# A change to a kernel

A Trainium2 kernel in Tile. Each change is traced through the code before it is run; then its result is given, and at the end why.

## The inputs

From the reference program:

~~~python
D_MODEL = 1024
BATCH = 1
SEQ = 512
DEPTH = 2
CHUNK = 64
Q_BLOCK = 128
EPS = 1e-6
ROPE_THETA = 10000.0
SB_HEAD_DIM = 64
SB_WIDTH = D_MODEL // 2
SB_HEADS = SB_WIDTH // SB_HEAD_DIM
DF_HEAD_DIM = 64
DF_WIDTH = D_MODEL - SB_WIDTH
DF_HEADS = DF_WIDTH // (2 * DF_HEAD_DIM)
MIX_WIDTH = SB_WIDTH + DF_WIDTH
PROJ_WIDTH = 3 * SB_WIDTH + 3 * DF_WIDTH
D_FF = 4 * D_MODEL
kernel_name = "hybrid_stickbreak_diffattn_sqrelu"
_drawn_inputs = setup_inputs
def setup_inputs(seed: int = 0) -> dict:
    key = jax.random.key(seed)
    ks = jax.random.split(key, 14)
    f32 = jnp.float32
    out_scale = (2.0 * DEPTH) ** -0.5
    x = jax.random.normal(ks[0], (BATCH, SEQ, D_MODEL), f32)
    w_in = jax.random.normal(ks[1], (DEPTH, D_MODEL, PROJ_WIDTH), f32) * D_MODEL ** -0.5
    w_o = jax.random.normal(ks[2], (DEPTH, MIX_WIDTH, D_MODEL), f32) * (MIX_WIDTH ** -0.5) * out_scale
    attn_norm = 1.0 + 0.02 * jax.random.normal(ks[3], (DEPTH, D_MODEL), f32)
    subln_norm = 1.0 + 0.02 * jax.random.normal(ks[4], (DEPTH, 2 * DF_HEAD_DIM), f32)
    lam_q1 = 0.1 * jax.random.normal(ks[5], (DEPTH, DF_HEAD_DIM), f32)
    lam_k1 = 0.1 * jax.random.normal(ks[6], (DEPTH, DF_HEAD_DIM), f32)
    lam_q2 = 0.1 * jax.random.normal(ks[7], (DEPTH, DF_HEAD_DIM), f32)
    lam_k2 = 0.1 * jax.random.normal(ks[8], (DEPTH, DF_HEAD_DIM), f32)
    mlp_norm = 1.0 + 0.02 * jax.random.normal(ks[9], (DEPTH, D_MODEL), f32)
    w_ff1 = jax.random.normal(ks[10], (DEPTH, D_MODEL, D_FF), f32) * D_MODEL ** -0.5
    w_ff2 = jax.random.normal(ks[11], (DEPTH, D_FF, D_MODEL), f32) * (D_FF ** -0.5) * out_scale
    final_norm = 1.0 + 0.02 * jax.random.normal(ks[12], (D_MODEL,), f32)
    return {"x": x, "w_in": w_in, "w_o": w_o, "attn_norm": attn_norm,
            "subln_norm": subln_norm, "lam_q1": lam_q1, "lam_k1": lam_k1,
            "lam_q2": lam_q2, "lam_k2": lam_k2, "mlp_norm": mlp_norm,
            "w_ff1": w_ff1, "w_ff2": w_ff2, "final_norm": final_norm}
def setup_inputs(seed=0):
    import zlib
    import numpy as np
    out = dict(_drawn_inputs(seed))
    spreads = {}
    factors = {'attn_norm': 4.3, 'subln_norm': 8.0, 'mlp_norm': 3.566, 'final_norm': 2.888}
    for name, (base, spread) in spreads.items():
        noise = np.random.default_rng([zlib.crc32(name.encode()), seed]).standard_normal(out[name].shape)
        drawn = base * np.exp(spread * noise) if base else spread * noise
        out[name] = __import__('jax').numpy.asarray(drawn.astype(out[name].dtype))
    for name, factor in factors.items():
        out[name] = (out[name] * factor).astype(out[name].dtype)
    return out
~~~

## The kernel

This version passes the check below. Parts that the changes do not touch are left out, as marked.

~~~python
import math
from contextlib import ExitStack
import concourse.bass as bass
import concourse.tile as tile
from concourse import mybir
from concourse.masks import make_identity
from concourse._compat import with_exitstack
F32 = mybir.dt.float32
F32R = mybir.dt.float32r
BF16 = mybir.dt.bfloat16
AF = mybir.ActivationFunctionType
ALU = mybir.AluOpType
AX = mybir.AxisListType
PSUM = bass.MemoryType.PSUM
P = 128
S = 512
D = 1024
L = 2
FF = 4096
KC = D // P
FC = FF // P
GROUPS = 4
GP = FC // GROUPS // 2
EPS = 1e-6
SCALE = 0.125
NEG = -1.0e30
MMC = 0.000422
ORDER = ("d0", "w0", "d1", "d2", "d3", "s0", "u0", "s1", "s2", "s3", "u2")
LAG2, LAG3, KSB = 2, 3, 8
MTB = 1
TB = 6
WARM = 8
RA, RB = (24, 26), (32, 31)
MAN = ()
APART = (("s", 0, 1), ("s", 3, 0), ("s", 3, 1))
_CTX = {}
ASIDE, PAD = 16, 64
BACK, SWAP, HALF, FINE = "back", "swap", "half", "fine"
FIRST_TURNS = [(BACK, a, b) for a in (0, 16, 32, 48) for b in (0, 16, 32, 48)]
FIRST_TURNS += [(BACK, a, b) for a, b in (
    (8, 8), (8, 24), (24, 8), (24, 24), (40, 40), (56, 56), (0, 8), (8, 16), (16, 8), (0, 24), (24, 16))]
FIRST_TURNS += [(w, a, b) for w in (SWAP, HALF, FINE) for a, b in ((0, 0), (0, 16), (16, 16), (16, 32), (16, 0))]
SECOND_TURNS = ((None, 0, 0), (None, 16, 16), (None, 0, 16), (BACK, 0, 0), (BACK, 16, 16), (HALF, 0, 0), (SWAP, 0, 0), (None, 32, 32))
DLY_R, DLY_D, DLY_S, DLY_Q = 3.5, 10.2, 9.0, 6.0
TAIL, ATT, DENSE, CAP = 6.0, 53.0, 145.0, 0.1
FORMS = ("11", "x3", "x2", "21", "x1", "x4", "22")
FORMS2 = ("11", "x3", "21", "x2", "x1", "x4", "22")
SIDE = {"11": 0, "x4": 1, "21": 2, "x1": 3, "x3": 4, "x2": 5, "22": 6}
HOME = {"11": 0, "x1": 0, "x3": 1, "x2": 1, "x4": 1, "22": 2, "21": 2}
CHAIN = {"11": "X", "x2": "X", "x1": "X", "22": "X", "x3": "V", "x4": "V", "21": "Y"}
SUMS = {"11": (1, 0), "x3": (0, 1), "x2": (0, 0), "21": (1, 0), "x1": (0, 1), "x4": (0, 0), "22": (1, 1)}
QUADS = ("11", "12", "22", "21")
SBQ, SBK, SBV, DFQ, DFK, DFV = (i * 512 for i in range(6))
def _unit_list():
    units = []
    def qk(l, cq, ck, b):
        units.append(("p", l, cq + b * P))
        units.append(("p", l, ck + b * P))
    for l in range(L):
        for item in ORDER:
            b = int(item[1])
            if item[0] == "d":
                units.append(("x", l, b, 0))
                units.append(("x", l, b, 1))
            elif item[0] == "s":
                qk(l, SBQ, SBK, b)
            elif item[0] == "w":
                units.extend(("w", l, part) for part in range(4))
            else:
                units.extend(("v", l, SBV + b * P, half) for half in range(2))
        for half in (1, 0):
            for j in range(4):
                units.append(("o", l, half, j))
        for g in range(GROUPS):
            if g == 0:
                units.extend(("1", l, f) for f in range(2 * GP))
            else:
                units.extend(("s", l, g, j, form) for j in range(2) for form in FORMS)
            for form in FORMS2:
                for c in range(GP // 2):
                    units.append(("f", l, g, form, c))
    return units
_UNITS = _unit_list()
def _turn_of(u):
    l, g = u[1], u[2]
    if u[0] == "s":
        n = ((l * 3 + g - 1) * 2 + u[3]) * 7 + FORMS.index(u[4])
        return FIRST_TURNS[n // 2]
    return SECOND_TURNS[l * GROUPS + g]
_INDEX = {u: i for i, u in enumerate(_UNITS)}
_RING = [i for i, u in enumerate(_UNITS) if u[0] not in "fs"]
_SLOT = {u: n for n, u in enumerate(_RING)}
_QUAD = [(l, g, q, c) for l in range(L) for g in range(GROUPS) for c in range(GP // 2) for q in QUADS]
_FIRST = [(l, g, j, q) for l in range(L) for g in range(1, GROUPS) for j in range(2) for q in QUADS]
class _Weights:
    def __init__(self, nc, dram, rawp, splp):
        self.nc, self.dram, self.rawp = nc, dram, rawp
        self.loaded = self.split = self.used = self.turn = 0
        self.raw, self.tiles, self.home, self.then = {}, {}, {}, {}
        self.depth = 3
        self.limit = len(_RING) // L
        self.eager = False
        self.pools = [splp]
        self.owner = {}
        self.rest_of = {}
    def load(self, n):
        while self.loaded < min(n, self.limit):
            i = _RING[self.loaded]
            t = self.rawp.tile([P, 1024], F32, tag="raw", name=f"raw{i}")
            self.nc.sync.dma_start(t, self.dram[self.loaded])
            self.raw[i] = t
            self.loaded += 1
    def round(self, o, src):
        if self.eager:
            return self.nc.vector.tensor_copy(o, src)
        return self.nc.scalar.activation(o, src, AF.Copy)
    def split_part(self, i, a, b):
        nc = self.nc
        if i not in self.tiles and i in self.home:
            self.tiles[i] = self.home[i]
        if i not in self.tiles:
            k = self.spot(i)
            self.owner[k] = i
            self.turn = k + 1
            kind = _UNITS[i][0]
            a, b_ = (0, _turn_of(_UNITS[i])[2]) if kind in "fs" else (0, ASIDE) if kind == "v" else (0, 0)
            hi, lo = (
                self.pools[k // 2].tile([P, 1024 + PAD], F32R, tag=f"w{n}", name=f"w{n}{i}")[:, at : at + 1024]
                for n, at in (("hi", a), ("lo", b_)))
            self.tiles[i] = (hi, lo)
        hi, lo = self.tiles[i]
        raw = self.first if (i, b) == (0, P) else self.raw[i]
        h = self.round(hi[:, a:b], raw[:, a:b])
        self.last = h, nc.vector.tensor_tensor(
            out=lo[:, a:b], in0=raw[:, a:b], in1=hi[:, a:b].bitcast(F32), op=ALU.subtract)
    def spot(self, i):
        n = 2 * len(self.pools) if _UNITS[i][0] in "1fs" else 2
        return self.turn % n if self.turn < n else 0
    def do_split(self, n, ahead=None):
        while self.split < min(n, len(_UNITS)):
            i = self.split
            kind = _UNITS[i][0]
            if ahead is not None and i > ahead and self.owner.get(self.spot(i), -1) >= ahead:
                break
            if kind not in "fs":
                self.load(_SLOT[i] + 1)
            self.split_part(i, 0, 1024)
            self.rest_of[i] = self.last[1]
            self.split += 1
            if kind not in "fs":
                self.load(_SLOT[i] + self.depth)
            for fn in self.then.pop(i, ()):
                fn()
    def next(self, kind, alone=False):
        i = self.used
        assert _UNITS[i][0] in kind
        self.used += 1
        if i > 0 and not alone:
            self.do_split(i + 2 * len(self.pools), i)
        return self.tiles.pop(i)
@with_exitstack
def trunk(ctx, tc, opened, xT, w, w2, w1, gfin, lamv, cos, sin, out):
    nc = tc.nc
    cp = ctx.enter_context(tc.tile_pool(name="cp", bufs=1))
    wraw = ctx.enter_context(tc.tile_pool(name="wraw", bufs=3))
    wspl = ctx.enter_context(tc.tile_pool(name="wspl", bufs=2))
    ps = ctx.enter_context(tc.tile_pool(name="ps", bufs=2, space=PSUM))
    dp = ctx.enter_context(tc.tile_pool(name="dp", bufs=1, space=bass.MemoryType.DRAM))
    banks = {"t": 2, "mm": 2, "s": 3, "o": 1}
    turn = [0]
    ring = [0]
    def bank(tag, name):
        if tag == "any":
            tag = ("mm", "s", "s", "mm", "s")[turn[0] % 5]
            turn[0] += 1
        ring[0] += tag == "s"
        return ps.tile([P, 512], F32, tag=tag, name=name, bufs=banks[tag])
    if MAN:
        ctx.enter_context(tc.manual_schedule(engines={getattr(mybir.EngineType, e) for e in MAN}))
    W = _Weights(nc, w, wraw, wspl)
    cp.tile([P, 32], F32, tag="lead", name="lead")
    begin = cp.tile([P, 192], F32, tag="begin", name="begin")
    g_all, W.first = begin[:, 0:64], begin[:, 64:192]
    x = cp.tile([P, KC, S], F32, tag="x", name="x")
    h_hi = cp.tile([P, KC, S], F32R, tag="h_hi", name="h_hi")
    h_lo = cp.tile([P, KC, S], F32R, tag="h_lo", name="h_lo")
    norms = cp.tile([P, 2, S], F32, tag="norms", name="norms")
    ssq, rbc = norms[:, 0, :], norms[:, 1, :]
    waves = cp.tile([P, 2, S], F32, tag="waves", name="waves")
    cos_t, sin_t = waves[:, 0, :], waves[:, 1, :]
    edge = cp.tile([P, S], F32, tag="edge", name="edge")
    ident = edge[:, 384:512]
    small = cp.tile([P, 64], F32, tag="small", name="small")
    lam_sm = small[:, 0:4].rearrange("p (l m) -> p l m", l=L)
    lam_ex = small[:, 4:8].rearrange("p (l m) -> p l m", l=L)
    raws = [wraw.tile([P, 1024], F32, tag="raw", name=f"raw{i}") for i in range(2)]
    nc.scalar.dma_start(begin, opened)
    nc.scalar.dma_start(raws[0][:, P : 4 * P], w[0][:, P : 4 * P])
    for c in range(KC):
        nc.sync.dma_start(x[:, c, :], xT[c])
        if c % 2 == 0:
            for i in range(c < 4, 2):
                nc.sync.dma_start(raws[i][:, c * P : (c + 2) * P], w[i][:, c * P : (c + 2) * P])
    W.raw = dict(enumerate(raws))
    W.loaded = 2
    W.load(3)
    make_identity(nc, ident)
    mhalf = small[:, 8:12]
    nc.vector.memset(mhalf, -0.5)
    nc.gpsimd.memset(edge[:, 0:384], 0.0)
    prime = small[:, 12:13]
    nc.scalar.activation(prime, mhalf[:, 0:1], AF.Exp)
    zeros = edge.bitcast(BF16)
    pw = bank("t", "warm")
    for _ in range(WARM):
        nc.tensor.matmul(pw, zeros[:, 0:128], zeros[:, 128:640], start=True, stop=True)
    def gcol(which, l, c):
        i = {"attn": l * 8, "mlp": 16 + l * 8, "final": 32, "sub": 40 + l}[which] + c
        return g_all[:, i : i + 1]
    nlam = small[:, 16:18]
    gsub = small[:, 20:22]
    rcol = small[:, 24:28]
    ms = small[:, 28:32]
    mean = small[:, 32:36]
    r2 = small[:, 36:40]
    fin = small[:, 40:64]
    def split(hi, lo, src):
        a = nc.scalar.activation(hi, src, AF.Copy)
        nc.vector.tensor_tensor(out=lo, in0=src, in1=hi.bitcast(F32), op=ALU.subtract)
        return a
    def split_less(hi, lo, src):
        a = nc.scalar.activation(hi, src, AF.Copy, scale=-1.0)
        nc.vector.scalar_tensor_tensor(
            out=lo, in0=src, scalar=-1.0, in1=hi.bitcast(F32), op0=ALU.mult, op1=ALU.subtract)
        return a
    def make_h(c, g):
        a = nc.scalar.activation(h_hi[:, c, :], x[:, c, :], AF.Copy, scale=g)
        return a, nc.vector.scalar_tensor_tensor(
            out=h_lo[:, c, :], in0=x[:, c, :], scalar=g, in1=h_hi[:, c, :].bitcast(F32),
            op0=ALU.mult, op1=ALU.subtract)
    def add_sq(c, first, sqt, eng=nc.gpsimd):
        if first:
            return nc.scalar.activation(ssq, x[:, c, :], AF.Square), None
        sq = sqt("sq")
        s = nc.scalar.activation(sq, x[:, c, :], AF.Square)
        return s, eng.tensor_tensor(out=ssq, in0=ssq, in1=sq, op=ALU.add)
    def behind(a, b):
        tc.add_manual_dep(a.ins, b.ins.name, mybir.DependencyInfo(
            mybir.DependencyClass.NoSync, mybir.DependencyReason.DATA), reason="order")
    W.behind = behind
    def rms_a(src, inv_n, col, name, floor=None, last=None):
        pt = bank("t" if floor is None else "s", "rs_" + name)
        for j in range(4):
            turned = nc.tensor.transpose(pt[:, j * P : (j + 1) * P], src[:, j * P : (j + 1) * P], ident)
            if last is not None:
                behind(turned, last)
        nc.vector.tensor_reduce(out=ms, in_=pt.rearrange("p (j f) -> p j f", j=4), axis=AX.X, op=ALU.add)
        if floor is None:
            nc.vector.tensor_scalar(out=ms, in0=ms, scalar1=inv_n, scalar2=EPS, op0=ALU.mult, op1=ALU.add)
        else:
            nc.vector.scalar_tensor_tensor(
                out=ms, in0=ms, scalar=inv_n, in1=floor, op0=ALU.mult, op1=ALU.add)
        nc.gpsimd.tensor_tensor(out=col, in0=ms, in1=mhalf, op=ALU.pow)
    def rms_square(src, name):
        pt = bank("t", "rs_" + name)
        for j in range(4):
            nc.tensor.transpose(pt[:, j * P : (j + 1) * P], src[:, j * P : (j + 1) * P], ident)
        nc.vector.tensor_reduce(out=mean, in_=pt.rearrange("p (j f) -> p j f", j=4), axis=AX.X, op=ALU.add)
        nc.vector.tensor_scalar(out=mean, in0=mean, scalar1=1.0 / D, scalar2=EPS, op0=ALU.mult, op1=ALU.add)
        nc.vector.reciprocal(r2, mean)
    def rms_b(bc, name, col, tag="t"):
        pt = bank(tag, "rb_" + name)
        for j in range(4):
            nc.tensor.transpose(pt[:, j * P : (j + 1) * P], col[:, j : j + 1].to_broadcast([P, P]), ident)
        nc.scalar.copy(bc, pt)
    def walked(t, way):
        n = t.shape[-1]
        if way == BACK:
            return t.rearrange("p (a b) -> p a b", b=32)[:, ::-1, :]
        if way == SWAP:
            return t.rearrange("p (a b c) -> p a b c", b=2, c=32)[:, :, ::-1, :]
        if way == HALF:
            return t.rearrange("p (a b c) -> p a b c", b=4, c=32)[:, :, ::-1, :]
        return t.rearrange("p (a b c) -> p a b c", b=2, c=16)[:, :, ::-1, :]
    def three(pt, a, b, first, last, goes_on=False, way=None):
        ah, al = a
        bh, bl = b
        if way:
            pt, bh, bl = (walked(e, way) for e in (pt, bh, bl))
        return (
            nc.tensor.matmul(pt, ah, bh, start=first, stop=False, skip_group_check=goes_on),
            nc.tensor.matmul(pt, ah, bl, start=False, stop=False, skip_group_check=goes_on),
            nc.tensor.matmul(pt, al, bh, start=False, stop=last, skip_group_check=goes_on))
    def hpair(c):
        return h_hi[:, c, :], h_lo[:, c, :]
    def wpair(u, c, n=P):
        return u[0][:, c * n : (c + 1) * n], u[1][:, c * n : (c + 1) * n]
    def block(name, tag="mm"):
        pt = bank(tag, name)
        u = W.next("px" if name[0] == "p" else "1")
        for c in range(KC):
            three(pt, wpair(u, c), hpair(c), c == 0, c == KC - 1)
            yield pt if c == KC - 1 else None
    def constants(a2):
        nc.sync.dma_start(cos_t, cos)
        nc.sync.dma_start(sin_t, sin)
        lam_in = a2.tile([P, L * 4 * 64], F32, tag="t", name="lam_in", bufs=TB)
        nc.sync.dma_start(lam_in, lamv.partition_broadcast(P))
        lam4 = lam_in.rearrange("p (l j d) -> p l j d", l=L, j=4)
        lam_pr = a2.tile([P, L, 2, 128], F32, tag="t", name="lam_pr", bufs=TB)[:, :, :, 0:64]
        for l in range(L):
            for m in range(2):
                nc.vector.tensor_mul(lam_pr[:, l, m, :], lam4[:, l, 2 * m, :], lam4[:, l, 2 * m + 1, :])
                nc.vector.tensor_reduce(out=lam_sm[:, l, m : m + 1], in_=lam_pr[:, l, m, :], axis=AX.X, op=ALU.add)
        nc.scalar.activation(lam_ex.rearrange("p l m -> p (l m)"), lam_sm.rearrange("p l m -> p (l m)"), AF.Exp)
        for l in range(L):
            li = 0.8 - 0.6 * math.exp(-0.3 * l)
            nc.vector.tensor_sub(nlam[:, l : l + 1], lam_ex[:, l, 1:2], lam_ex[:, l, 0:1])
            nc.vector.tensor_scalar_add(nlam[:, l : l + 1], nlam[:, l : l + 1], -li)
            nc.vector.tensor_scalar_mul(gsub[:, l : l + 1], gcol("sub", l, 0), 1.0 - li)
    opened_by = []
    for l in range(L):
        with ExitStack() as actx:
            am = actx.enter_context(tc.tile_pool(name=f"am{l}", bufs=1))
            ap_ = actx.enter_context(tc.tile_pool(name=f"at{l}", bufs=1))
            a2 = actx.enter_context(tc.tile_pool(name=f"a2{l}", bufs=2))
            a3 = actx.enter_context(tc.tile_pool(name=f"a3{l}", bufs=2))
            md_hi = am.tile([P, 4, S], F32R, tag="mdh", name=f"mdh{l}")
            md_lo = ap_.tile([P, 4, S], F32R, tag="mdl", name=f"mdl{l}")
            vs = ap_.tile([P, 4, 8, P], F32R, tag="vs", name=f"vs{l}")
            vd_hi = ap_.tile([P, 4, 512], F32R, tag="vdh", name=f"vdh{l}")
            vd_lo = ap_.tile([P, 4, 512], F32R, tag="vdl", name=f"vdl{l}")
            ms_hi, ms_lo = vd_hi, vd_lo
            turned_ = ap_.tile([P, 2816], F32R, tag="turned", name=f"turned{l}")
            xh, xl, zh, zl = (turned_[:, a:b] for a, b in ((0, 896), (896, 1792), (1792, 2304), (2304, 2816)))
            firsts = [turned_[:, a : a + 1280].rearrange("p (a t) -> p a t", a=2)[:, :, 0:256] for a in (0, 896)]
            nc.gpsimd.memset(zh[:, 0:128].bitcast(F32), 0.0)
            nc.gpsimd.memset(zl[:, 0:128].bitcast(F32), 0.0)
            def tt(name):
                return a2.tile([P, S], F32, tag="t", name=name, bufs=TB)
            def parts(name):
                return a2.tile([P, 2, 2, S], F32R, tag="hl", name=name)
            if l == 0:
                W.eager = True
                W.split_part(0, 0, P)
                W.eager = False
                opened = make_h(0, gcol("attn", 0, 0))
                behind(opened[1], W.last[1])
                W.split_part(1, 0, 2 * P)
                for a, b in zip(W.last, opened):
                    behind(a, b)
                ahead = W.last
                W.split_part(0, P, 2 * P)
                for a, b in zip(W.last, ahead):
                    behind(a, b)
                for c in range(1, KC):
                    if c % 2 == 0:
                        for i in range(2):
                            W.split_part(i, c * P, (c + 2) * P)
                            if (c, i) == (2, 0):
                                for a, b in zip(W.last, opened):
                                    behind(a, b)
                    opened = make_h(c, gcol("attn", 0, c))
                    if c == 1:
                        for a, b in zip(opened, W.last):
                            behind(a, b)
                W.split = 2
            else:
                pts, halfway, opened = opened_by.pop()
            first = W.split
            for i in range(2):
                W.home[first + i] = tuple(
                    m[:, 2 * i : 2 * i + 2, :].rearrange("p e t -> p (e t)") for m in (md_hi, md_lo))
            if l:
                W.do_split(first + 1)
                behind(W.last[0], halfway[0])
                ahead = W.last[0]
                W.do_split(first + 2)
                behind(W.last[0], ahead)
                behind(W.last[1], opened[1])
            squares = [add_sq(c, c == 0, tt, nc.vector) for c in range(KC)]
            behind(squares[0][0], opened[0])
            behind(squares[1][1], opened[1])
            for a, b in zip(squares[1:], squares):
                behind(a[0], b[0])
            W.do_split(first + 1)
            if l == 0:
                behind(squares[2][0], W.last[0])
                behind(squares[2][1], W.last[1])
            W.do_split(first + 2)
            if l:
                behind(squares[4][0], W.last[0])
                behind(squares[4][1], W.last[1])
            else:
                constants(a2)
            def evict_v(pt, b, half):
                for n in range(2):
                    tb = 2 * half + n
                    src, r = pt[:, 256 * n : 256 * n + 256], rcol[:, tb : tb + 1]
                    hi, lo = (vs[:, tb, 2 * b : 2 * b + 4, a : a + 64] for a in (0, 64))
                    src = src.rearrange("p (h e) -> p h e", h=4)
                    nc.scalar.activation(hi, src, AF.Copy, scale=r)
                    nc.vector.scalar_tensor_tensor(
                        out=lo, in0=src, scalar=r, in1=hi.bitcast(F32), op0=ALU.mult, op1=ALU.subtract)
                if half == 1:
                    for i in (b, b + 1):
                        ready[("vs", i)] = clock[0] + 2.5
            def values_of(b):
                pts = [bank("mm", f"p{l}u{b}{half}") for half in range(2)]
                for part in range(2):
                    u = W.next("v")
                    for half, pt in enumerate(pts):
                        for n in range(4):
                            c = 4 * part + n
                            wh, wl = wpair(u, n, 256)
                            for q in range(2):
                                o = pt[:, 256 * q : 256 * q + 256]
                                t = slice((2 * half + q) * P, (2 * half + q + 1) * P)
                                nc.tensor.matmul(o, h_hi[:, c, t], wh, start=c == q == 0, stop=False)
                                nc.tensor.matmul(o, h_hi[:, c, t], wl, start=False, stop=False)
                                nc.tensor.matmul(o, h_lo[:, c, t], wh, start=False, stop=c == KC - 1 and q == 1)
                            if c == KC - 1:
                                evict_v(pt, b, half)
                            yield
            def all_values():
                pts = [bank(tag, f"p{l}w{tb}") for tb, tag in enumerate(("s", "s", "s", "o"))]
                for part in range(4):
                    u = W.next("w")
                    for n in range(2):
                        c = 2 * part + n
                        wide = wpair(u, n, 512)
                        for tb, pt in enumerate(pts):
                            h = [e[:, c, tb * P : (tb + 1) * P] for e in (h_hi, h_lo)]
                            W.product = three(pt, h, wide, c == 0, c == KC - 1)[2]
                            if c == KC - 1:
                                hi, lo, r = vd_hi[:, tb, :], vd_lo[:, tb, :], rcol[:, tb : tb + 1]
                                nc.scalar.activation(hi, pt, AF.Copy, scale=r)
                                nc.vector.scalar_tensor_tensor(
                                    out=lo, in0=pt, scalar=r, in1=hi.bitcast(F32), op0=ALU.mult, op1=ALU.subtract)
                            yield
                for i in range(4):
                    ready[("vd", i)] = clock[0] + 2.5
            stacks = {}
            heads = {}
            tops = {}
            ends = {}
            later = []
            def defer(delay, fn):
                later.append((clock[0] + delay, fn))
                later.sort(key=lambda e: e[0])
            def stack_tiles(kind, b, which):
                nm = f"{l}{kind}{b}{which}"
                if which == "k":
                    pair = a2.tile([P, 2, 2, S], F32R, tag="stk", name="st" + nm)
                    out = [pair[:, 0], pair[:, 1], pair]
                else:
                    out = [a2.tile([P, 2, S], F32R, tag="stq", name="st" + nm)]
                stacks[(kind, b, which)] = out
                return out
            def move(dst, src):
                nc.sync.dma_start(dst.bitcast(F32), src.bitcast(F32))
            def evict_s(pt, kind, b, which):
                nm = f"{l}{kind}{b}{which}"
                t = tt("t" + nm)
                nc.vector.scalar_tensor_tensor(
                    out=t, in0=pt, scalar=SCALE if which == "q" else 1.0, in1=rbc, op0=ALU.mult, op1=ALU.mult)
                if which == "q":
                    heads[("hl", b)] = parts("hl" + nm)
                hl = heads[("hl", b)][:, :, "qk".index(which), :]
                split(hl[:, 0, :], hl[:, 1, :], t)
                def stack():
                    st = stack_tiles(kind, b, which)
                    for m in range(2):
                        r = slice(64 * m, 64 * m + 64)
                        if which == "q":
                            move(st[0][:, m, :], hl[r, :, :])
                        else:
                            for half in range(2):
                                move(st[half][:, m, :], hl[r, half, :].unsqueeze(1).to_broadcast([64, 2, S]))
                if which == "q":
                    defer(DLY_Q, stack)
                else:
                    stack()
                    ready[(kind, b)] = clock[0] + DLY_S
            def evict_d(pt, kind, b, which):
                nm = f"{l}{kind}{b}{which}"
                u, v = tt("u" + nm), tt("v" + nm)
                nc.vector.tensor_mul(u, pt, cos_t)
# ... lines 489 to 510 left out
            def scores(pt, st, m, i):
                wp = P * (i + 1)
                q = st["q"][0]
                k, kl, pair = st["k"]
                qs = slice(i * P, (i + 1) * P)
                if i == 0:
                    both = pt[:, 0:256].rearrange("p (a k) -> p a k", a=2)
                    nc.tensor.matmul(both, q[:, m, qs], pair[:, :, m, 0:P], start=True, stop=True)
                    return
                nc.tensor.matmul(pt[:, 0:wp], q[:, m, qs], k[:, m, 0:wp], start=True, stop=False)
                nc.tensor.matmul(pt[:, 0:wp], q[:, m, qs], kl[:, m, 0:wp], start=False, stop=True)
            def s1_sb(u):
# ... lines 523 to 525 left out
                for i in (2 * half, 2 * half + 1):
# ... lines 527 to 530 left out
                    keep = a2.tile([P, S], F32, tag="ks", name="keep" + nm, bufs=KSB)
                    sig = a2.tile([P, S], F32, tag="ks", name="sig" + nm, bufs=KSB)
                    C = a3.tile([P, S + 1], F32, tag="C", name="C" + nm)
# ... lines 534 to 547 left out
            def s1_df(u):
# ... lines 549 to 551 left out
                if half == 0:
                    tops[b] = a3.tile([P, 4], F32, tag="top", name=f"top{l}{b}", bufs=3)
                top = tops[b]
                for i in (2 * half, 2 * half + 1):
                    wd = P * (i + 1)
                    nm = f"{l}d{b}{i}"
                    sm = a3.tile([P, 5], F32, tag="sm", name="sm" + nm, bufs=4)
# ... lines 559 to 561 left out
                    for m in range(2):
                        pt = bank("s", f"S{nm}{m}") if both is None else both[:, 256 * m : 256 * m + 256]
                        scores(pt, st, m, i)
                        p = a2.tile([P, S], F32, tag="ks", name=f"p{nm}{m}", bufs=KSB)
# ... lines 566 to 600 left out
            def table(fn, last):
                a = nc.scalar.activation(prime, mhalf[:, 0:1], fn)
                behind(a, last)
# ... lines 604 to 621 left out
            def s3(u, parts_):
# ... lines 623 to 653 left out
                if kind == "s":
                    if m == 0:
                        heads[("mt", b)] = a2.tile([P, S], F32, tag="mt", name=f"mt{l}{b}", bufs=MTB)
# ... lines 657 to 662 left out
                else:
                    os_ = a2.tile([P, S], F32, tag="mt", name=f"os{l}{b}", bufs=MTB)
# ... lines 665 to 667 left out
                    rc = a3.tile([P, 4], F32, tag="rc", name=f"rc{l}{b}")
# ... lines 669 to 680 left out
            def ok(key):
                return ready.get(key, 1e9) <= clock[0]
            late = []
            def start_norm():
                b, os_, sqo, rc = late[0]
                floor = a3.tile([P, 4], F32, tag="floor", name=f"floor{l}{b}")
                nc.vector.scalar_tensor_tensor(
                    out=floor, in0=tops[b], scalar=EPS, in1=tops[b], op0=ALU.mult, op1=ALU.mult)
                rms_a(sqo, 1.0 / P, rc, f"d{l}{b}", floor)
                return 0.43
            def finish():
                b, os_, _, rc = late.pop(0)
                rb = tt(f"rb{l}{b}")
                rms_b(rb, f"d{l}{b}", rc, "s")
                nc.gpsimd.tensor_mul(os_, os_, rb)
                split(md_hi[:, b, :], md_lo[:, b, :], os_)
                return 0.43
# ... lines 698 to 710 left out
            def values(u, parts_):
                while not ok(("v" + u["kind"], u["b"])):
                    yield 0
                yield from s3(u, parts_)
# ... lines 715 to 737 left out
            def wo(half):
                for j in range(4):
                    u = W.next("o")
                    for dd in range(2):
                        db = 2 * j + dd
                        pt = bank("mm" if half else "any", f"wo{l}{half}{db}")
                        for e in range(4):
                            a = u[0][:, e * 256 + dd * P : e * 256 + dd * P + P]
                            b_ = u[1][:, e * 256 + dd * P : e * 256 + dd * P + P]
                            mh, ml = (md_hi, md_lo) if half else (ms_hi, ms_lo)
                            three(pt, (a, b_), (mh[:, e, :], ml[:, e, :]), e == 0, e == 3)
                            if e < 3:
                                yield 3 * 0.216
# ... lines 751 to 755 left out
            def dense(pts):
# ... lines 757 to 773 left out
                def walk(name, kind, b, which):
                    if kind in "wu":
                        for _ in all_values() if kind == "w" else values_of(b):
                            yield None
                    else:
                        yield from block(name, "mm")
# ... lines 780 to 796 left out
                yield from wo(1)
            at = attn()
            done = 2 * KC * 3 * 0.216 if l else 0.0
            spent = credit = 0.0
            live = True
            for cost in dense(pts if l else None):
# ... lines 803 to 807 left out
                while live and credit > 0:
                    c = next(at, None)
                    if c is None:
                        live = False
# ... lines 812 to 817 left out
            clock[0] = 1e8
            for c in at:
                left += c
            print("attn", l, "dense", done, "spent", spent, "left", left)
# ... lines 822 to 825 left out
        with ExitStack() as fctx:
            fe = fctx.enter_context(tc.tile_pool(name=f"fe{l}", bufs=1))
            fp = fctx.enter_context(tc.tile_pool(name=f"ff{l}", bufs=1))
            f2 = fctx.enter_context(tc.tile_pool(name=f"f2{l}", bufs=2))
            last = l == L - 1
            y = {q: (fe if q == (0, 0) else fp).tile([P, 2, 512], F32, tag=f"y{q[0]}{q[1]}", name=f"y{q[0]}{q[1]}_{l}")
                 for q in ((0, 0), (1, 0), (0, 1), (1, 1))}
            def quad(g, q, c):
                return w2[((l * GROUPS + g) * GP // 2 + c) * len(QUADS) + QUADS.index(q)]
            kept = {(k, c): fp.tile([P, 1024], F32, tag=f"q{k}{c}", name=f"q{k}{c}_{l}")
# ... lines 836 to 838 left out
            for j in range(2):
                hi = fp.tile([P, 7, 2, 256], F32R, tag=f"Ah{j}", name=f"Ah{j}_{l}")
                lo = fp.tile([P, 3648], F32R, tag=f"Al{j}", name=f"Al{j}_{l}")[:, 0 : 7 * 520]
                lo = lo.rearrange("p (k b) -> p k b", k=7)[:, :, 0:512].rearrange("p k (a t) -> p k a t", a=2)
                sides.append([hi, lo])
            hx = [fp.tile([P, 3, 4, 256], F32R, tag=f"hx{n}", name=f"hx{n}_{l}") for n in "hl"]
            def fetch(g, form, c):
                t = W.raw[_INDEX[("f", l, g, form, c)]] = kept[(HOME[form], c)]
                nc.sync.dma_start(t, quad(g, "12" if form == "x3" else form, c))
                if form == "x3":
                    nc.gpsimd.dma_start(t, quad(g, "22", c), accum_op=ALU.add)
            def grow(g, form, q, c):
                t = W.raw[_INDEX[("f", l, g, form, c)]] = kept[(HOME[form], c)]
                if q == form:
                    nc.sync.dma_start(t, quad(g, q, c))
                else:
                    nc.gpsimd.dma_start(t, quad(g, q, c), accum_op=ALU.add)
            def on_chip(g, c):
                t = W.raw[_INDEX[("f", l, g, "x4", c)]] = kept[(1, c)]
                nc.vector.tensor_tensor(out=t, in0=t, in1=kept[(2, c)], op=ALU.add)
            def then(unit, fn, *args):
                W.then.setdefault(_INDEX[unit], []).append(lambda: fn(*args))
# ... lines 861 to 863 left out
            def bring(n, role):
                if n == len(groups):
                    return
                if role not in spots:
                    spots[role] = wraw.tile([P, 1024], F32, tag="raw", name=f"first_{role}{l}")
                g, j = groups[n]
                quads = {"a": ("11",), "b": ("12", "11"), "c": ("22",), "d": ("21",), "e": ("12", "22")}[role]
                for q in quads:
                    at = w1[_FIRST.index((l, g, j, q))]
                    if q == quads[0]:
                        nc.sync.dma_start(spots[role], at)
                    else:
                        nc.gpsimd.dma_start(spots[role], at, accum_op=ALU.add)
                for form in serves[role]:
                    W.raw[_INDEX[("s", l, g, j, form)]] = spots[role]
            def add(to, by):
                nc.vector.tensor_tensor(out=spots[to], in0=spots[to], in1=spots[by], op=ALU.add)
            def skip():
                W.turn = (W.turn + 1) % 4
            def let_load():
                W.limit += len(_RING) // L if not last else 0
                W.load(W.loaded + W.depth)
# ... lines 886 to 920 left out
            if not last:
                park = dp.tile([KC, P, S], F32, tag="park", name="park")
                for c in range(KC):
                    nc.sync.dma_start(park[c], x[:, c, :])
            def tt2(out, a, b, op):
                return nc.vector.tensor_tensor(out=out, in0=a, in1=b, op=op)
            def evict_whole(pt, k):
                pair, which = k // 2, k % 2
                F = spots["de"[pair % 2]].rearrange("p (a t) -> p a t", a=4)
# ... lines 930 to 950 left out
            def scaled(out, c0, half, other, op):
                for c in range(4):
                    a = nc.vector.scalar_tensor_tensor(
                        out=out[:, c, :], in0=x[:, c0 + c, half], scalar=gcol("mlp", l, c0 + c), in1=other[:, c, :],
                        op0=ALU.mult, op1=op)
                    behind(a, ends["h"][1])
# ... lines 957 to 974 left out
            def temp(k, name):
                if k == 3:
                    return bank("o", name)
                while ring[0] % 3 != k:
                    bank("s", "skip")
                return bank("s", name)
            def chunk(j, k):
                return x[:, ((4, 5, 6, 7), (4, 5, 0, 1))[j][k], :]
            def quad_group(g, j, banks_):
                nm = f"{l}{g}{j}"
                X, V, Y = (temp(k, f"{n}{nm}") for k, n in zip(banks_, "XVY"))
                sx, v3 = x[:, 2, :], x[:, 3, :]
                F = [chunk(j, k) for k in range(4)]
# ... lines 988 to 991 left out
                for form in FORMS:
# ... lines 993 to 995 left out
                    for pr in range(2):
                        for c in range(4):
                            at = 512 * pr + P * c
                            three(to[:, 256 * pr : 256 * pr + 256], (u[0][:, at : at + P], u[1][:, at : at + P]),
                                  (h[0][:, c, :], h[1][:, c, :]),
                                  form in ("11", "x3") and pr == c == 0, pr == 1 and c == 3, True,
                                  _turn_of(("s", l, g, j, form))[0])
                    if form == "11":
                        nc.scalar.copy(Y, X)
# ... lines 1005 to 1031 left out
            def rest_of_forms(j, form):
                F = [chunk(j, k) for k in range(4)]
                hi, lo = ([e[:, k, :, :].rearrange("p a t -> p (a t)") for k in range(7)] for e in sides[j])
                if form == "21":
                    split(hi[2], lo[2], F[3])
                elif form == "x2":
                    split_less(hi[5], lo[5], F[2])
                elif form == "22":
                    tt2(F[3], F[2], F[3], ALU.subtract)
                    split(hi[6], lo[6], F[3])
            fresh = set() if last else set(y)
            def place(tb, j):
                return y[(tb // 2, j)][:, tb % 2, :]
# ... lines 1045 to 1057 left out
            def forth(tb, j):
                pt = bank("t", f"xT{tb}{j}")
                for k in range(4):
                    nc.tensor.transpose(pt[:, k * P : (k + 1) * P], x[:, 4 * j + k, tb * P : (tb + 1) * P], ident)
                nc.scalar.activation(place(tb, j), pt, AF.Copy, scale=-1.0 if j else 1.0)
            columns, rests = {}, []
            def back(c):
                pt = bank("t", f"yT{l}{c}")
                for tb in range(4):
                    nc.tensor.transpose(pt[:, tb * P : (tb + 1) * P], place(tb, c // 4)[:, c % 4 * P : (c % 4 + 1) * P], ident)
                columns[c] = nc.vector.tensor_tensor(
                    out=x[:, c, :], in0=x[:, c, :], in1=pt, op=ALU.add if c < 4 else ALU.subtract)
                return make_h(c, gcol("attn", l + 1, c))
            def square(tb, j):
                return nc.scalar.activation(
                    ft(f"junk{tb}{j}"), place(tb, j), AF.Square, accum_out=fin[:, 4 * tb + 4 + j : 4 * tb + 5 + j])
            def add_half(bank_):
                o = place(3, 1)[:, 0:256]
                return nc.vector.scalar_tensor_tensor(
                    out=o, in0=bank_[:, 0:256], scalar=r2[:, 3:4], in1=o, op0=ALU.mult, op1=ALU.add)
            def last_row(bank_):
                half = [place(3, 1)[:, 0:256], bank_[:, 0:256]]
                m = [fin[:, n : n + 1] for n in (16, 17, 18, 19, 0)]
                by = r2[:, 3:4]
                ends = [nc.scalar.activation(
                    ft(f"junk3{n}")[:, 0:256], half[n], AF.Square, scale=by if n else 1.0,
                    accum_out=m[4] if n else m[1]) for n in range(2)]
                part = nc.vector.tensor_scalar(
                    out=m[2], in0=m[0], scalar1=m[1], scalar2=D * EPS, op0=ALU.add, op1=ALU.add)
                whole = nc.vector.tensor_tensor(out=m[4], in0=m[4], in1=m[2], op=ALU.add)
                nc.gpsimd.tensor_tensor(out=m[3], in0=m[4], in1=mhalf[:, 0:1], op=ALU.pow)
                return ends, part, whole
            def store_last(bank_):
                o = place(3, 1)
                done = store(3, 0, True)
                for n in range(2):
                    cols = slice(256 * n, 256 * n + 256)
                    nc.vector.scalar_tensor_tensor(
                        out=o[:, cols], in0=bank_[:, 0:256] if n else o[:, cols],
                        scalar=fin[:, 19:20], in1=x[:, 0, 0:256] if n else gf[1][:, cols], op0=ALU.mult, op1=ALU.mult)
                    nc.sync.dma_start(out[3, :, 512 + 256 * n : 768 + 256 * n], o[:, cols])
                return done
            def root(tb):
                m = [fin[:, 4 * tb + 4 + n : 4 * tb + 5 + n] for n in range(4)]
                s = nc.vector.tensor_scalar(
                    out=m[2], in0=m[0], scalar1=m[1], scalar2=D * EPS, op0=ALU.add, op1=ALU.add)
                nc.gpsimd.tensor_tensor(out=m[3], in0=m[2], in1=mhalf[:, 0:1], op=ALU.pow)
                return s
            def weigh(tb, j):
                o = place(tb, j)
                return nc.vector.tensor_mul(o, o, gf[j])
            def store(tb, j, weighed):
                o = place(tb, j)
                r = fin[:, 4 * tb + 7 : 4 * tb + 8]
                if weighed:
                    done = nc.scalar.activation(o, o, AF.Copy, scale=r)
                else:
                    done = nc.vector.scalar_tensor_tensor(
                        out=o, in0=o, scalar=r, in1=gf[j], op0=ALU.mult, op1=ALU.mult)
                (nc.scalar if (tb, j) == (3, 0) else nc.sync).dma_start(out[tb, :, 512 * j : 512 * j + 512], o)
                return done
            def in_order(*steps):
                for p, q in zip(steps[1:], steps):
                    behind(p, q)
            gf = [x[:, 2, :], x[:, 3, :]]
            def ft(name):
                n = turn[0] = turn[0] + 1
                return x[:, 4 + n % 4, :]
            for g in range(GROUPS):
# ... lines 1127 to 1133 left out
                else:
                    for k in range(2 * GP):
# ... lines 1136 to 1142 left out
                        h_form(min(k - 1, 5) if last and k < 7 else k)
                        for form, at in (("x3", 3), ("21", 5)):
                            if k == at:
                                for c in range(GP // 2):
                                    fetch(0, form, c)
# ... lines 1148 to 1150 left out
                for form in FORMS2:
# ... lines 1152 to 1171 left out
                    for n, (c, i, r, part) in enumerate(work):
# ... lines 1173 to 1177 left out
                        mine = [m for m, e in enumerate(work) if e[2:] == (r, part)]
                        pt, b_ = to[r], wpair(u, i, 512)
                        if part:
                            pt = halves[part - 1][:, 0:256]
                            b_ = [e[:, 256 * part - 256 : 256 * part] for e in b_]
                        three(pt, (hi[:, SIDE[form], rs], lo[:, SIDE[form], rs]), b_,
                              opens and n == mine[0] and part < 2, n == mine[-1], not opens,
                              None if part else _turn_of(("f", l, g, form, c))[0])
                        if tail and last and n == 3:
                            squares += [square(0, 0), seed, square(1, 0)]
# ... lines 1188 to 1237 left out
def _layout(inputs):
# ... lines 1239 to 1241 left out
    for i, n in enumerate(_RING):
        u = _UNITS[n]
        kind, l = u[0], u[1]
        if kind == "p":
# ... lines 1246 to 1292 left out
def kernel(**inputs):
# ... lines 1294 to 1301 left out
    for name, a in laid.items():
        arrays[f"in_{name}"] = a
        args.append(nc.dram_tensor(f"in_{name}", a.shape, _mybir.dt.from_np(a.dtype), kind="ExternalInput").ap())
    args.append(nc.dram_tensor("out_xT", (4, P, D), F32, kind="ExternalOutput").ap())
# ... lines 1306 to 1310 left out
~~~

## The check

Each version is built for the chip and then run in the instruction-level simulator with its race detector on. The run must end, and the outputs must be finite and agree with the reference within bounds. A version can fail by a data race, a semaphore race, a deadlock, NaN or inf, wrong values, a read of memory that it has not written, or a refusal by the build. The simulator fills memory that was never written with NaN and refuses most reads of bytes that still belong to an earlier tile. Tile gives a tile its slot at its first write; tiles of one tag take their slots in the order in which the code first writes them, while other ready work may be reordered; a deadlock over slots is found when the kernel is built.

## Change 1, to the kernel above

~~~diff
--- before.py
+++ after.py
@@ -123,7 +123,7 @@
             self.owner[k] = i
             self.turn = k + 1
             kind = _UNITS[i][0]
-            a, b_ = (0, _turn_of(_UNITS[i])[2]) if kind in "fs" else (0, ASIDE) if kind == "v" else (0, 0)
+            a, b_ = _turn_of(_UNITS[i])[1:] if kind in "fs" else (0, ASIDE) if kind == "v" else (0, 0)
             hi, lo = (
                 self.pools[k // 2].tile([P, 1024 + PAD], F32R, tag=f"w{n}", name=f"w{n}{i}")[:, at : at + 1024]
                 for n, at in (("hi", a), ("lo", b_)))
@@ -285,7 +285,7 @@
     def three(pt, a, b, first, last, goes_on=False, way=None):
         ah, al = a
         bh, bl = b
-        if way:
+        if 0:
             pt, bh, bl = (walked(e, way) for e in (pt, bh, bl))
         return (
             nc.tensor.matmul(pt, ah, bh, start=first, stop=False, skip_group_check=goes_on),
~~~

### Trace

1. Hunk 1, in `split_part`: for kinds "f" and "s" the pair `a, b_` changes from `(0, turn[2])` to `_turn_of(...)[1:]`. It touches the start of the view into the `whi` tile of `[P, 1024 + PAD]` and the local name `a`. Hunk 2, in `three`: `if way:` becomes `if 0:`, so `walked` is never applied to `pt`, `bh` and `bl` of the first and second MLP products.

2. Does hunk 2 change any sum? `walked` permutes blocks of 32 or 16 columns, and it is applied alike to `pt`, `bh` and `bl`. Output column k meets moving column k with or without it. For BACK on 256 columns, the old order was blocks 7 to 0 and the new order is 0 to 7. The same 256 PSUM columns get the same products. The stationary `ah`, `al` never was walked.

3. Does hunk 2 disturb the written bits? By the Trainium skill's PSUM page, a start matmul clears the bits over the whole 2 KiB bank for the quadrants written, and later matmuls overwrite where a bit is clear and add where it is set. The start flags stay (`pr == c == 0`), the bank is the same, and the columns are the same set. The plain 2-D operands are legal for TensorE and have at most 512 columns. The hunk is neutral.

4. Do the new offsets run out of the tile? The largest first offset in FIRST_TURNS is 56, from (56, 56). 56 + 1024 = 1080, below 1088. Offsets in SECOND_TURNS reach 32. The index is in range too: n at most (5·2+1)·7+6 = 83, 83 // 2 = 41, and FIRST_TURNS has 16 + 11 + 15 = 42 entries. `[1:]` of a three-tuple unpacks into two values. The view fits.

5. What else reads `a`? The signature is `def split_part(self, i, a, b)`, and after the tile is made come `self.round(hi[:, a:b], raw[:, a:b])` and `out=lo[:, a:b], in0=raw[:, a:b], in1=hi[:, a:b].bitcast(F32)`. The assignment `a, b_ = ...` overwrites the parameter `a`. The second offset has its own name `b_`, so `b` survives; `a` does not. The generator that slices the tiles unpacks its own `at`, and restores nothing.

6. Why was that harmless before? Every branch put 0 in `a`, and tile-making calls come with a = 0: `split_part(0, 0, P)`, `split_part(1, 0, 2 * P)`, and `do_split`'s `split_part(i, 0, 1024)`. Later partial calls such as `split_part(0, P, 2 * P)` find `i` in `self.tiles` and skip the assignment. Kinds p, x, w, 1, o and v still get 0.

7. First trips for kinds "f" and "s". Layer 0, group 0, "f": SECOND_TURNS[0] = (None, 0, 0), a = 0, whole 0:1024 written. Group 1, j = 0, "s": n = 0..6, turns 0..3, all a = 0. Group 1, j = 1, "11": n = 7, turn 3, a = 0. Form "x3": n = 8, turn 4 = (BACK, 16, 0), so a = 16. The hi view starts at element 16 of the tile, and the writes cover view columns 16:1024, tile elements 32..1039. View columns 0:16 of hi (tile elements 16..31) and of lo (elements 0..15) get no write.

8. Does anything fill those 16 columns? `do_split` makes one call per unit, then moves `self.split` on. `home` is filled only for the units split at each layer's opening. No other printed line writes a `whi`/`wlo` tile. Nothing fills them.

9. Are they read? In `quad_group`, `at = 512 * pr + P * c` with pr = c = 0 gives `u[0][:, 0:P]` and `u[1][:, 0:P]` as stationary operands. That includes columns 0..15, on the first product of form "x3". The line that fetches `u` in `quad_group` is left out, but the printed operands are of the pair that `split_part` made. The slot of tag `whi`/`wlo` rotates over earlier units, so these bytes hold an earlier tile's data, or were never written if that slot is new. Either way the read has no writer in this tile.

10. Middle and last trips: group 1 "f" has (None, 16, 16), so `wpair(u, i, 512)` with i = 0 reads the missing 0:16 again. The last group has (None, 32, 32) and misses 32 columns. The fault recurs, but the one in step 9 comes first.

11. Weighing: hunk 2 and the offsets are sound; no semaphore, tag or space changes. The clobbered `a` leaves 16 columns unwritten on every schedule, and TensorE reads them. If the check did not refuse the read, stale weights would give wrong values, or fresh memory would give NaN; the refusal comes before both. The forecast is a read of bytes that this tile never wrote.

Verdict before the run: it reads memory that it has not written, or goes out of bounds (chance of passing: 3 in 100).

### Result

The version read memory that it had not written, or went out of bounds.

~~~text
RuntimeError: Attempt to read data for sbuf tensor whi62_3535 (id: 442) accessed memory that's potentially conflicting with
  - whi58_3412 (line 128, id: 434)
~~~

## Trying a fix

Steps 5 and 7 found this fault. Unit 62 is layer 0, group 1, j = 1, form "x3", so `whi62` has offset 16 and the overwritten `a` skips its first 16 view columns. They still belong to `whi58`, four units earlier. The repair needs a separate offset name.

~~~diff
--- before.py
+++ after.py
@@ -124,8 +124,8 @@
             self.turn = k + 1
             kind = _UNITS[i][0]
-            a, b_ = _turn_of(_UNITS[i])[1:] if kind in "fs" else (0, ASIDE) if kind == "v" else (0, 0)
+            a_, b_ = _turn_of(_UNITS[i])[1:] if kind in "fs" else (0, ASIDE) if kind == "v" else (0, 0)
             hi, lo = (
                 self.pools[k // 2].tile([P, 1024 + PAD], F32R, tag=f"w{n}", name=f"w{n}{i}")[:, at : at + 1024]
-                for n, at in (("hi", a), ("lo", b_)))
+                for n, at in (("hi", a_), ("lo", b_)))
             self.tiles[i] = (hi, lo)
         hi, lo = self.tiles[i]
~~~

The parameter `a` stays 0 for every "f" and "s" unit, so both views are written over all 1024 columns before any product reads them. The largest offset, 56, ends at 1080 of 1088 elements, and no tile size, tag or order changes. Leaving out `walked` keeps the same products in the same PSUM columns. The remaining risk is a left-out line that relies on the former offset or column order, which seems small. Chance of passing: 94 in 100.

The patched version passed the check.

The check passed, which confirms that a separate name for the hi offset ends the read of old bytes; the patched version was not run on a chip. The patch cures the fault: 0:1024 of both views is written again. It adds no order and gives up nothing: the new offsets and `if 0:` both stay. They passed together; no run tested `if 0:` alone.

## Why change 1 failed

The rule comes from the check, which refuses most reads of bytes that still belong to an earlier tile: every column that a product takes from a view needs a write in its own tile. Before the change the hi offset of every kind was 0, so storing it in the parameter `a` did no harm.

A chip would be harmed as well: by the code, the first 16 columns of each part of unit 62, and as many columns as the first offset in later units, would be old bytes, giving wrong products (not run).

The trace in hindsight. The forecast was right. Step 5 decided it by finding the overwritten `a`, and step 7 placed the first failure at n = 8. Step 9 left open whether the bytes were stale or never written; the message settles it as stale for the hi tile. Step 9 also leaned on a left-out line for the fetch of `u`, as it said. The pass of the patched version, which keeps `if 0:` and the new offsets, agrees with steps 2 to 4.

To carry over. When a change gives a new value to a name inside a function, check whether later lines still need its old value, as here that of a parameter. An assignment that always stored 0 can hide the reuse until the first nonzero value.
